# A change to a kernel

A Trainium2 kernel in Tile. Each change is traced through the code before it is run; then its result is given, and at the end why.

## The inputs

From the reference program:

~~~python
D_MODEL = 1024
BATCH = 1
SEQ = 1024
DEPTH = 1
DEC_BATCH = 1
DEC_SEQ = 256
PAST_LEN = 128
D_PLE = 256
D_CONV = D_MODEL // 2
D_RWKV = D_MODEL // 2
HEAD_SIZE = 64
N_HEADS = D_RWKV // HEAD_SIZE
LORA_W = 64
LORA_A = 64
LORA_G = 128
D_FF = 11 * D_MODEL // 4
NORM_EPS = 1e-6
GN_EPS = HEAD_SIZE * 1e-5
IN_SIZES = (D_CONV, D_CONV, D_CONV, D_RWKV, D_RWKV, D_RWKV,
            LORA_W + LORA_A, LORA_W + LORA_A, LORA_G, D_MODEL, D_MODEL)
IN_COLS = sum(IN_SIZES)
kernel_name = 'hybrid_bidir_conv_rwkv7_encoder'
_drawn_inputs = setup_inputs
def setup_inputs(seed: int = 0) -> dict:
    key = jax.random.key(seed)
    ks = iter(jax.random.split(key, 48))
    L = DEPTH
    def nrm(shape, scale):
        return scale * jax.random.normal(next(ks), shape, jnp.float32)
    def gain(shape):
        return 1.0 + nrm(shape, 0.05)
    return {
        'x_prompt': nrm((BATCH, SEQ, D_MODEL), 1.0),
        'x_sample': nrm((DEC_BATCH, DEC_SEQ, D_MODEL), 1.0),
        'p_prompt': nrm((DEPTH, BATCH, SEQ, D_PLE), 1.0),
        'p_sample': nrm((DEPTH, DEC_BATCH, DEC_SEQ, D_PLE), 1.0),
        'norm_mix_pre': gain((L, D_MODEL)),
        'norm_mix_post': gain((L, D_MODEL)),
        'norm_ffn_pre': gain((L, D_MODEL)),
        'norm_ffn_post': gain((L, D_MODEL)),
        'norm_ple_post': gain((L, D_MODEL)),
        'w_in': nrm((L, D_MODEL, IN_COLS), D_MODEL ** -0.5),
        'conv_w': nrm((L, 3, D_CONV), 3 ** -0.5),
        'conv_b': nrm((L, D_CONV), 0.02),
        'w_branch_a': nrm((L, D_CONV, D_MODEL), D_CONV ** -0.5),
        'shift_mu': jax.random.uniform(next(ks), (L, 2, LORA_W + LORA_A), jnp.float32, 0.2, 0.8),
        'decay_w0': -3.0 + nrm((L, 2, D_RWKV), 1.5),
        'decay_w2': nrm((L, 2, LORA_W, D_RWKV), 0.1),
        'iclr_a0': nrm((L, 2, D_RWKV), 0.5),
        'iclr_a2': nrm((L, 2, LORA_A, D_RWKV), LORA_A ** -0.5),
        'gate_g2': nrm((L, LORA_G, D_RWKV), LORA_G ** -0.5),
        'k_k': 0.85 + nrm((L, D_RWKV), 0.05),
        'k_a': 1.0 + nrm((L, D_RWKV), 0.05),
        'r_k': nrm((L, N_HEADS, HEAD_SIZE), 0.1),
        'gn_w': gain((L, D_RWKV)),
        'gn_b': nrm((L, D_RWKV), 0.02),
        'w_branch_b': nrm((L, D_RWKV, D_MODEL), D_RWKV ** -0.5),
        'w_out': nrm((L, D_MODEL, D_MODEL), D_MODEL ** -0.5),
        'w_up': nrm((L, D_MODEL, 2 * D_FF), D_MODEL ** -0.5),
        'ffn_conv_w': nrm((L, 3, 2 * D_FF), 3 ** -0.5),
        'ffn_conv_b': nrm((L, 2 * D_FF), 0.02),
        'w_down': nrm((L, D_FF, D_MODEL), D_FF ** -0.5),
        'w_ple': nrm((L, D_PLE, D_MODEL), D_PLE ** -0.5),
        'w_ple_gate': nrm((L, D_MODEL, D_MODEL), D_MODEL ** -0.5),
    }
def setup_inputs(seed=0):
    import zlib
    import numpy as np
    out = dict(_drawn_inputs(seed))
    spreads = {}
    factors = {'conv_b': 4.466,
     'decay_w2': 3.699,
     'k_k': 3.633,
     'k_a': 3.395,
     'gn_w': 3.322,
     'gn_b': 8.0,
     'ffn_conv_b': 3.845}
    for name, (base, spread) in spreads.items():
        noise = np.random.default_rng([zlib.crc32(name.encode()), seed]).standard_normal(out[name].shape)
        drawn = base * np.exp(spread * noise) if base else spread * noise
        out[name] = __import__('jax').numpy.asarray(drawn.astype(out[name].dtype))
    for name, factor in factors.items():
        out[name] = (out[name] * factor).astype(out[name].dtype)
    return out
~~~

## The kernel

This version passes the check below. Parts that the changes do not touch are left out, as marked.

~~~python
import numpy as np
import concourse.bass as bass
import concourse.tile as tile
from concourse import mybir
F32 = mybir.dt.float32
F32R = mybir.dt.float32r
AF = mybir.ActivationFunctionType
ALU = mybir.AluOpType
PSUM = bass.MemoryType.PSUM
DRAM = bass.MemoryType.DRAM
D = 1024
T = 1280
NT = 10
NCH = 20
DC = 512
FF = 2816
TTS = ((0, 512), (512, 512), (1024, 256))
SEQS = ((0, 1024), (1024, 256))
EXPC = float(np.exp(-0.5))
OFF = dict(hc=0, b=512, c=1024, r=1536, k=2048, v=2560, zf=3072, zb=3200, gd=3328,
           gc=3456, gr=4480)
C_ID = 0
# ... lines 23 to 50 left out
class B:
    def __init__(self, tc, I, O):
        self.tc, self.nc, self.I, self.O = tc, tc.nc, I, O
    def sb(self, pool, shape, dt=F32, tag=None, bufs=None):
        kw = {} if bufs is None else dict(bufs=bufs)
        return pool.tile(shape, dt, name=tag, tag=tag, **kw)
    def split(self, x, hi, lo, lo_eng=None):
# ... lines 58 to 60 left out
    def weight(self, pool, src, tag, bufs, lo_eng=None, raws=2, dma=None):
        nc = self.nc
        K, M = src.shape
        kt = K // 128
        raw = self.sb(pool, [128, kt, M], F32, "raw", raws)
        lo = self.sb(pool, [128, kt, M], F32R, tag + "l", bufs)
        hi = self.sb(pool, [128, kt, M], F32R, tag + "h", bufs)
# ... lines 68 to 100 left out
def build(tc, I, O, dbg=None, upto=99):
    b = B(tc, I, O)
    nc = tc.nc
    sb = b.sb
    V, A, G, PE, SP = nc.vector, nc.scalar, nc.gpsimd, nc.tensor, nc.sync
    def tok(name, i, n=1):
        if i < 8:
            return I[name + "_prompt"][0, i * 128:(i + n) * 128, :]
        return I[name + "_sample"][0, (i - 8) * 128:(i - 8 + n) * 128, :]
# ... lines 110 to 113 left out
        if dbg is not None and name in dbg:
            SP.dma_start(dbg[name], ap)
    open_pools = {}
    def pool(name, bufs=1, space=None, side=None):
        kw = {}
        if space is not None:
            kw["space"] = space
        if side is not None:
            kw["side"] = side
        cm = tc.tile_pool(name=name, bufs=bufs, **kw)
        p = cm.__enter__()
        open_pools[id(p)] = cm
        return p
    def close(*ps):
        for p in ps:
            open_pools.pop(id(p)).__exit__(None, None, None)
# ... lines 130 to 136 left out
    d_ob = dram([T, DC], "d_ob")
# ... lines 138 to 142 left out
    ident = cst[:, C_ID:C_ID + 128]
# ... lines 144 to 154 left out
    PE, V, A, G, SP = (Pin(e) for e in free)
    pmm = pool("pmm", 2, PSUM)
    pt = pool("pt", 2, PSUM)
    psm = pool("psm", 1, PSUM)
    wp = pool("wp", 1, side="right")
    wq = pool("wq", 1, side="right")
# ... lines 161 to 168 left out
        PE.matmul(out, sh, mh, start=k == 0, stop=False)
        PE.matmul(out, sh, ml, start=False, stop=False)
        PE.matmul(out, sl, mh, start=False, stop=k == last)
    sides = []
    soon = []
    def side(fs):
        sides.extend(fs)
# ... lines 176 to 180 left out
    class Block:
        parts, us, ahead, every = 1, 13.0, 4, 4
        def __init__(self, off, evac, begin=None, done=None):
            self.off, self.evac, self.begin, self.done = off, evac, begin, done
        def load(self, _):
            self.raw = sb(wp, [128, 8, 128], F32, "raw", 2)
            SP.dma_start(self.raw, w_in(self.off).rearrange("(k p) m -> p k m", p=128))
# ... lines 188 to 192 left out
        def units(self):
            hi, lo = self.w
# ... lines 195 to 197 left out
                ps = sb(pmm, [128, 512], F32, "mm")[:, 0:n]
# ... lines 199 to 204 left out
    class VBlock:
        parts, us, ahead, every = 2, 26.0, 44, 4
        def __init__(self, par):
            self.par, self.raw, self.w = par, [], []
        def load(self, kb):
            src = I["w_in"][0, :, OFF["v"]:OFF["v"] + DC].rearrange("(k p) (h q v) -> q k p h v", p=128, q=2, v=64)[self.par]
            raw = sb(wp, [128, 4, 256], F32, "raw", 2)
            for k in range(4):
                SP.dma_start(raw[:, k, :].rearrange("p (h v) -> p h v", v=64), src[kb * 4 + k])
            self.raw.append(raw)
        def split(self, kb):
            if kb == 0:
                hi, lo = sb(wp, [128, 4, 256], F32R, "wh", 2), sb(wp, [128, 4, 256], F32R, "wl", 2)
            elif self.par == 0:
                hi, lo = sb(wq, [128, 4, 256], F32R, "cvy"), sb(wq, [128, 4, 256], F32R, "cvp")
            else:
                hl = sb(wk, [128, 2, 4, 256], F32R, "ZL2")
                hi, lo = hl[:, 0], hl[:, 1]
# ... lines 223 to 226 left out
        def units(self):
            for i2 in range(5):
                ps = sb(pmm, [128, 2, 256], F32, "mm")
                for j in range(2):
                    tk = slice((2 * i2 + j) * 128, (2 * i2 + j + 1) * 128)
                    for k in range(8):
                        hi, lo = self.w[k // 4]
                        mm3(ps[:, j, :], (U[:, k, 0, tk], U[:, k, 1, tk]), (hi[:, k % 4, :], lo[:, k % 4, :]), k, 7)
                        yield 0.33
                vt = sb(wq, [128, 2, 256], F32, "gth", 2)
                A.copy(vt, ps)
                SP.dma_start(d_v[self.par, i2 * 256:(i2 + 1) * 256, :].rearrange("(j p) m -> p j m", p=128), vt)
    class Fill:
# ... lines 240 to 245 left out
        def load_next(self):
            if self.nl < len(self.q):
                x, p = self.q[self.nl]
                x.load(p)
                self.nl += 1
        def split_next(self):
            if self.ns < len(self.q):
                x, p = self.q[self.ns]
                yield from x.split(p)
                self.ns += 1
                self.load_next()
        def unit(self):
            if self.cur is None:
                self.cur = self.items[self.at].units()
                self.at += 1
                nxt = self.items[self.at].parts if self.at < len(self.items) else 0
                self.todo = [self.split_next() for _ in range(nxt)]
                self.n = 0
            t = next(self.cur, None)
            x = self.items[self.at - 1]
            if t is None:
                self.cur = None
                while self.todo:
# ... lines 269 to 271 left out
            if self.n >= x.ahead and self.n % x.every == 0 and self.todo:
                self.prepare()
            self.left -= t
            return t
        def prepare(self):
            if next(self.todo[0], self) is self:
                self.todo.pop(0)
        def run(self, us):
            self.debt += us
            while self.debt > 0:
                self.step()
        def step(self):
            t = self.unit()
            if t is not None:
                self.debt -= t
# ... lines 287 to 290 left out
        def until(self, n):
            while self.at < n or (self.at == n and self.cur is not None):
                self.step()
            self.debt = 0.0
    zs, ks, kks, kns, S1 = {}, {}, {}, {}, {}
    def z_block(d):
        def begin():
            S1["z"] = sb(p1, [128, 1284], F32, "t5", 3)
            for c in (0, 1025, 1026, 1283):
                G.memset(S1["z"][:, c:c + 1], 0.0)
        def ev(ps, t0, n, po):
            A.copy(S1["z"][:, po:po + n], ps)
        def done():
            z = S1["z"]
            zl, zh = sb(p1, [128, T], F32R, f"zl{d}"), sb(p1, [128, T], F32R, f"zh{d}")
            z32 = sb(p1, [128, T], F32, "o5", 4)
            fs = []
            for (s0, n), (po, _) in zip(SEQS, SEQP):
                sh = po - 1 if d == 0 else po + 1
                fs += [lambda s0=s0, n=n, po=po, sh=sh: V.tensor_tensor(z32[:, s0:s0 + n], z[:, sh:sh + n], z[:, po:po + n], ALU.subtract),
                       lambda s0=s0, n=n, po=po: V.scalar_tensor_tensor(z32[:, s0:s0 + n], z32[:, s0:s0 + n], pc("shift_mu", d), z[:, po:po + n], ALU.mult, ALU.add)]
            fs += [lambda: A.activation(z32[0:64, :], z32[0:64, :], AF.Tanh),
                   lambda: A.copy(zh, z32),
                   lambda: V.tensor_tensor(zl, z32, zh.bitcast(F32), ALU.subtract)]
            side(fs)
            zs[d] = (zh, zl)
        return Block(OFF["zf" if d == 0 else "zb"], ev, begin, done)
    def gd_block():
        def begin():
            S1["g32"] = sb(p1, [128, T], F32, "t5", 3)
        def ev(ps, t0, n, po):
            A.activation(S1["g32"][:, t0:t0 + n], ps, AF.Tanh, scale=0.5)
        def done():
            g = S1["g32"]
            gh, gl = sb(p1b, [128, T], F32R, "k", 2), sb(p1b, [128, T], F32R, "gl")
            S1["g"] = gh, gl
            side([lambda: V.tensor_scalar(g, g, 0.5, 0.5, ALU.mult, ALU.add),
                  lambda: A.copy(gh, g),
                  lambda: V.tensor_tensor(gl, g, gh.bitcast(F32), ALU.subtract)])
        return Block(OFF["gd"], ev, begin, done)
    def g_out(i):
        gh, gl = S1["g"]
        tk = slice(i * 128, (i + 1) * 128)
        ps = sb(pt, [128, DC], F32, "tp")
        mm3(ps, (gh[:, tk], gl[:, tk]), S1["g2"], 0, 0)
        gt = sb(wq, [128, DC], F32, "gth", 2)
        A.copy(gt, ps)
        SP.dma_start(d_g[:, tk, :].rearrange("q t m -> t q m"), gt.rearrange("t (q m) -> t q m", q=2))
    def k_block(hp):
        def begin():
            ks[hp] = sb(p1b, [128, T], F32, "k", 2)
        def ev(ps, t0, n, po):
            A.copy(ks[hp][:, t0:t0 + n], ps)
        def done():
            kk = kks[hp] = sb(p1b, [128, T], F32, "kk", 1)
            sq = S1["sq"] = sb(p1, [128, T], F32, "t5", 3)
            side([lambda: V.tensor_scalar(kk, ks[hp], pc("k_k", hp), None, ALU.mult),
# ... lines 348 to 350 left out
    def kk_norm(hp):
        ps = sb(psm, [128, 3 * 512], F32, "sm")
        for t0, n in TTS:
            PE.matmul(ps[:, t0:t0 + n], cs1[:, 1300:1428], S1["sq"][:, t0:t0 + n], start=True, stop=True)
        n2 = kns[hp] = sb(p1, [128, T], F32, "t5", 3)
        V.tensor_scalar(n2, ps[:, 0:T], 1e-24, None, ALU.max)
        side([lambda t=t: V.reciprocal(n2[:, t:t + 320], n2[:, t:t + 320]) for t in range(0, T, 320)])
        side([lambda: V.tensor_tensor(n2, n2, kks[hp], ALU.mult)])
    def r_block(hp):
        def begin():
            S1["r"] = sb(p1, [128, T], F32, "o5", 4)
        def ev(ps, t0, n, po):
            A.copy(S1["r"][:, t0:t0 + n], ps)
        def done():
            x = S1["r"]
            rk = S1["rk"] = sb(p1, [128, T], F32, "t5", 3)
            side([lambda: to_in(0, "r", hp, x),
                  lambda: V.scalar_tensor_tensor(rk, x, pc("r_k", hp), ks[hp], ALU.mult, ALU.mult)])
        return Block(OFF["r"] + hp * 128, ev, begin, done)
    def bonus(hp, i):
        if (hp, i) == (0, 0):
            S1["bn"] = sb(psm, [128, NT, 8], F32, "bn")
        PE.matmul(S1["bn"][:, i, hp:hp + 5:4], S1["rk"][:, i * 128:(i + 1) * 128], ind, start=True, stop=True)
        if (hp, i) == (3, NT - 1):
            V.tensor_copy(bon, S1["bn"])
    def lora(d, hp, which):
        hs, rows = slice(hp * 128, (hp + 1) * 128), slice(64 * which, 64 * which + 64)
        run_side()
        ps = sb(psm, [128, 3 * 512], F32, "sm")
        for t0, n in TTS:
            mm3(ps[:, t0:t0 + n], (lw[d][0][rows, hs], lw[d][1][rows, hs]), (zs[d][0][rows, t0:t0 + n], zs[d][1][rows, t0:t0 + n]), 0, 0)
        if which == 0:
            L = sb(p1, [128, NCH, 65], F32, "o5", 4)
            lo = 1 if d == 0 else 0
            z0 = 0 if d == 0 else 64
            G.memset(L[:, :, z0:z0 + 1], 0.0)
            A.activation(L[:, :, lo:lo + 64], ps[:, 0:T].rearrange("p (c t) -> p c t", t=64), AF.Tanh,
# ... lines 388 to 390 left out
            side([lambda: V.tensor_scalar(L[:, :, lo:lo + 64], L[:, :, lo:lo + 64], 1.0, None, ALU.add),
                  lambda: V.tensor_tensor_scan(Lv, cs1[:, 0:1300], Lv, 0.0, ALU.mult, ALU.add),
                  lambda: to_in(d, "L", hp, Lf, 130)])
        else:
            a = sb(p1, [128, T], F32, "o5", 4)
            kd = sb(p1, [128, T], F32, "o5", 4)
            A.activation(a, ps[:, 0:T], AF.Tanh, bias=half[:, 8 + 4 * d + hp:8 + 4 * d + hp + 1], scale=0.5)
            side([lambda: V.tensor_scalar(kd, a, half[:, 16 + hp:17 + hp], half[:, 20 + hp:21 + hp], ALU.mult, ALU.add),
                  lambda: G.tensor_tensor(kd, kd, ks[hp], ALU.mult),
# ... lines 400 to 404 left out
    def conv(i):
        def begin_hc():
            cv["p"] = sb(wq, [128, 1284], F32, "cvp")
            for c in (0, 1025, 1026, 1283):
                G.memset(cv["p"][:, c:c + 1], 0.0)
        def begin_b():
            p = cv["p"]
            y = cv["y"] = sb(wq, [128, 1284], F32, "cvy")
            soon.extend([lambda: V.tensor_scalar(y[:, 1:1283], p[:, 1:1283], pc("conv_w", 4 + i), pc("conv_b", i), ALU.mult, ALU.add),
                  lambda: V.scalar_tensor_tensor(y[:, 1:1283], p[:, 0:1282], pc("conv_w", i), y[:, 1:1283], ALU.mult, ALU.add),
                  lambda: V.scalar_tensor_tensor(y[:, 1:1283], p[:, 2:1284], pc("conv_w", 8 + i), y[:, 1:1283], ALU.mult, ALU.add)])
        def ev_hc(ps, t0, n, po):
            A.copy(cv["p"][:, po:po + n], ps)
        def ev_c(ps, t0, n, po):
            V.tensor_tensor(cv["p"][:, po:po + n], ps, cv["p"][:, po:po + n], ALU.mult)
        def ev_b(ps, t0, n, po):
            run_side(3, (soon,))
            V.tensor_tensor(cv["y"][:, po:po + n], ps, cv["y"][:, po:po + n], ALU.mult)
            SP.dma_start(d_yc[i * 128:(i + 1) * 128, t0:t0 + n], cv["y"][:, po:po + n])
        return [Block(OFF["hc"] + i * 128, ev_hc, begin_hc), Block(OFF["c"] + i * 128, ev_c),
                Block(OFF["b"] + i * 128, ev_b, begin_b)]
    def gate(which, j):
        def ev(ps, t0, n, po):
            t = sb(wq, [128, 512], F32, "gth", 2)
            A.activation(t[:, 0:n], ps, AF.Tanh, scale=0.5)
            SP.dma_start(d_th[which][j * 128:(j + 1) * 128, t0:t0 + n], t[:, 0:n])
        return Block(OFF["gc" if which == 0 else "gr"] + j * 128, ev)
    items = [z_block(0), z_block(1), gd_block()]
    for hp in range(4):
        items += [k_block(hp), r_block(hp)]
    items += [VBlock(0), VBlock(1)]
    for i in range(4):
        items += conv(i)
    for j in range(8):
        items += [gate(0, j), gate(1, j)]
    left = sum(x.us for x in items)
    first_branch = len(items)
    TAIL = 20.0
    MG, U2, xss = [], [], {}
    br = {}
    class Branch:
        parts, us, ahead, every = 1, 6.4, 2, 3
        def __init__(self, which, j):
            self.which, self.j = which, j
        def load(self, _):
            self.raw = sb(wp, [128, 4, 128], F32, "raw", 2)
            SP.dma_start(self.raw, I[("w_branch_a", "w_branch_b")[self.which]][0, :, self.j * 128:(self.j + 1) * 128].rearrange("(k p) m -> p k m", p=128))
        def split(self, _):
            self.w = sb(wp, [128, 4, 128], F32R, "wh", 2), sb(wp, [128, 4, 128], F32R, "wl", 2)
            A.copy(self.w[0], self.raw)
            yield
            V.tensor_tensor(self.w[1], self.raw, self.w[0].bitcast(F32), ALU.subtract)
        def gate(self):
            if self.which == 0:
                self.th = sb(ab, [128, T], F32, "aj", 3)
            else:
                self.th = sb(wq, [128, T], F32, ("cvp", "cvy")[self.j % 2])
            SP.dma_start(self.th, d_th[self.which][self.j * 128:(self.j + 1) * 128, :])
        def units(self):
            (hi, lo), th, j = self.w, self.th, self.j
            for q, (t0, n) in enumerate(TTS):
                xh, xl = br[self.which][q]
                ps = sb(pmm, [128, 512], F32, "mm")[:, 0:n]
                for k in range(4):
                    mm3(ps, (hi[:, k, :], lo[:, k, :]), (xh[:, k, :], xl[:, k, :]), k, 3)
                    yield n / 512 * 0.65
                t = th[:, t0:t0 + n]
                V.scalar_tensor_tensor(t, t, 1.0, ps, ALU.add, ALU.mult)
                if self.which == 1:
                    a, mh, ml = br["a", j].th[:, t0:t0 + n], MG[q][:, j, 0, :], MG[q][:, j, 1, :]
                    side([lambda t=t, a=a: V.tensor_tensor(t, t, a, ALU.add),
                          lambda t=t, mh=mh: A.copy(mh, t),
                          lambda t=t, mh=mh, ml=ml: V.tensor_tensor(ml, t, mh.bitcast(F32), ALU.subtract)])
            if self.which == 0:
                br["a", j] = self
            else:
                run_side()
                if j + 2 < 8:
                    br["i", 1, j + 2].gate()
                if j + 3 < 8:
                    br["i", 0, j + 3].gate()
    class Out:
        ahead, every = 4, 4
        def __init__(self, h, tiles, parts):
            self.h, self.tiles, self.parts, self.raw, self.us = h, tiles, parts, [], 0
        def load(self, p):
            raw = sb(wp, [128, 2, 512], F32, "raw", 2)
            SP.dma_start(raw, I["w_out"][0, p * 256:p * 256 + 256, self.h * 512:self.h * 512 + 512].rearrange("(k p) m -> p k m", p=128))
            self.raw.append(raw)
        def split(self, p):
            if p % 2 == 0:
                tg = ("yc", "ob")[self.h] + str(p // 2)
                br["wo", self.h, p // 2] = sb(ab, [128, 4, 512], F32R, tg + "h"), sb(ab, [128, 4, 512], F32R, tg + "l")
            hi, lo = (t[:, 2 * (p % 2):2 * (p % 2) + 2, :] for t in br["wo", self.h, p // 2])
            A.copy(hi, self.raw[p])
            yield
            V.tensor_tensor(lo, self.raw[p], hi.bitcast(F32), ALU.subtract)
        def units(self):
            for i in self.tiles:
                for h in ((self.h,) if self.parts else (0, 1)):
                    yield from half_out(i, h)
                    if not self.parts and turns.get(i):
                        yield from to_u2(turns[i][h])
    HALF = 3
    turns = {4: (0, 1), 5: (2, 3), 8: (4, 5), 9: (6, 7)}
    def half_out(i, h):
        q = min(i // 4, 2)
        tk = slice(i * 128 - TTS[q][0], (i + 1) * 128 - TTS[q][0])
        if i < HALF or h == 0:
            br["m", i] = sb(pm5, [128, 3 * 512], F32, "mm")
        hs = slice(h * 512, (h + 1) * 512)
        ps = br["m", i][:, hs]
        for k in range(8):
            hi, lo = br["wo", h, k // 4]
            mm3(ps, (MG[q][:, k, 0, tk], MG[q][:, k, 1, tk]), (hi[:, k % 4, :], lo[:, k % 4, :]), k, 7)
# ... lines 520 to 533 stand in the diff
        def root(nm, eps):
            ms, s = sb(wg, [128, 1], F32, nm + "ms", 2), sb(wg, [128, 1], F32, nm + "s", 2)
            V.tensor_scalar(ms, S[nm], 1.0 / D, eps, ALU.mult, ALU.add)
            A.activation(s, ms, AF.Sqrt)
            S[nm] = ms, s
        def scaled(nm, src, g):
            rs = b.newton(wg, *S[nm], 1, nm, V)
            V.scalar_tensor_tensor(xs, src, rs, g, ALU.mult, ALU.mult)
# ... lines 542 to 552 stand in the diff
        q = min(i // 4, 2)
        if q == len(U2):
            U2.append(sb(gp, [128, 8, 2, TTS[q][1]], F32R, f"MG{q}"))
        tk = slice(i * 128 - TTS[q][0], (i + 1) * 128 - TTS[q][0])
        for j in range(2):
            ps = sb(pmm, [128, 4, 128], F32, "mm")
            for k in range(4):
                PE.transpose(ps[:, k, :], xss[i][:, (4 * j + k) * 128:(4 * j + k + 1) * 128], ident)
                yield 0.11
            uh = U2[q][:, 4 * j:4 * j + 4, 0, tk]
            A.copy(uh, ps)
            V.tensor_tensor(U2[q][:, 4 * j:4 * j + 4, 1, tk], ps, uh.bitcast(F32), ALU.subtract)
    for j in range(8):
        for which in range(2):
            br["i", which, j] = Branch(which, j)
    order = [(0, 0), (0, 1)] + [x for j in range(8) for x in ((1, j), (0, j + 2)) if x[1] < 8]
    items += [br["i", w, j] for w, j in order]
    first_out = len(items)
    items += [Out(0, range(HALF), 4), Out(1, range(HALF), 4)]
    for i in range(HALF, NT):
        items.append(Out(1, (i,), 0))
    fill = Fill(items, left)
    go = fill.run
    p0 = pool("p0", 1, side="right")
    gmix = sb(p0, [128, D], F32, "gmix")
    prow = sb(p0, [48, 128], F32, "prow")
    pcol = sb(cp, [128, 48], F32, "pcol")
    PC, at = {}, 0
    X0 = {}
    def load_x0(i):
        if i < NT:
            X0[i] = sb(p0, [128, D], F32, "x", 4)
            SP.dma_start(X0[i], tok("x", i))
    def stats(i):
        xs = S1["xs", i] = sb(p0, [128, D], F32, "xs", 2)
        ss = sb(p0, [128, 1], F32, "ss", 2)
        A.activation(xs, X0[i], AF.Square, accum_out=ss)
        ms = S1["ms", i] = sb(p0, [128, 1], F32, "ms", 2)
        V.tensor_scalar(ms, ss, 1.0 / D, 1e-6, ALU.mult, ALU.add)
        s = S1["s", i] = sb(p0, [128, 1], F32, "s", 2)
        A.activation(s, ms, AF.Sqrt)
    def scale(i):
        rs = b.newton(p0, S1["ms", i], S1["s", i], 1, "n0", V)
        V.scalar_tensor_tensor(S1["xs", i], X0[i], rs, gmix, ALU.mult, ALU.mult)
    for i in range(4):
        load_x0(i)
        if i == 0:
            SP.dma_start(gmix, I["norm_mix_pre"].broadcast_to((128, D)))
        if i == 1:
            SP.dma_start(cst, I["consts"][:, 0:C_EARLY])
    fill.load_next()
    for name, n in (("conv_w", 12), ("conv_b", 4), ("shift_mu", 2), ("decay_w0", 8),
# ... lines 605 to 607 left out
        SP.dma_start(prow[at:at + n, :], flat.rearrange("(r p) -> r p", p=128))
        PC[name] = at
        at += n
    pc = lambda name, i: pcol[:, PC[name] + i:PC[name] + i + 1]
    half = sb(cp, [128, 24], F32, "half")
    fill.load_next()
    lw, smalls = [], []
    def small(name, parts):
        raw = sb(p0, [128, DC], F32, "sm", 2)
        for dst, src in parts(raw):
            SP.dma_start(dst, src)
        smalls.append((name, raw))
# ... lines 620 to 623 left out
    for i in range(NT):
        load_x0(i + 4)
        if i + 1 < NT:
            stats(i + 1)
        pss = []
        for j in range(2):
            ps = sb(pt, [128, 4, 128], F32, "tp")
            for k in range(4):
                PE.transpose(ps[:, k, :], S1["xs", i][:, (4 * j + k) * 128:(4 * j + k + 1) * 128], ident)
            uh = U[:, 4 * j:4 * j + 4, 0, i * 128:(i + 1) * 128]
            A.copy(uh, ps)
            pss.append((ps, uh))
        if i + 1 < NT:
            scale(i + 1)
        for j, (ps, uh) in enumerate(pss):
            V.tensor_tensor(U[:, 4 * j:4 * j + 4, 1, i * 128:(i + 1) * 128], ps, uh.bitcast(F32), ALU.subtract)
        if i == 1:
            for _ in fill.split_next():
                pass
        if i == 3:
            ps = sb(pt, [128, 4, 128], F32, "tp")
            PE.transpose(ps[:, 0, 0:at], prow[0:at, :], ident[0:at, 0:at])
            V.tensor_copy(pcol[:, 0:at], ps[:, 0, 0:at])
# ... lines 647 to 649 left out
        if i in (7, 8, 9):
            name, raw = smalls[i - 7]
            hi, lo = sb(p1, [128, DC], F32R, name + "h"), sb(p1, [128, DC], F32R, name + "l")
            A.copy(hi, raw)
            V.tensor_tensor(lo, raw, hi.bitcast(F32), ALU.subtract)
            lw.append((hi, lo))
# ... lines 656 to 658 left out
        go((0, 0, 0, 0, 1.3, 1.3, 1.3, 1.2, 2.5, 2.5)[i])
    S1["g2"] = lw[2]
    close(p0)
    p1b = pool("p1b", 1, side="right")
    cs1 = sb(p1b, [128, C_WI - C_EARLY], F32, "cs1")
    SP.dma_start(cs1, I["consts"][:, C_EARLY:C_WI])
    def mix(n, jobs, lead=0.0):
        go(lead)
        run_side()
        for j in jobs:
            j()
            go((12.0 - lead) / len(jobs))
        fill.until(n + 1)
    def rates(hp):
        js = [lambda i=i: bonus(hp, i) for i in range(NT)]
# ... lines 674 to 676 left out
    fill.until(3)
    mix(3, [lambda i=i: g_out(i) for i in range(NT)], 3.0)
# ... lines 679 to 682 left out
    go(1.0)
    for j in rates(3):
        j()
        go(0.8)
    run_side()
    close(p1b, p1, psm, pt)
    pg = pool("pg", 2, PSUM)
    pa = pool("pa", 1, PSUM)
    wg = pool("wg", 1, side="right")
    wk = pool("wk", 1, side="right")
# ... lines 693 to 702 left out
    halves = [slice(0, 64), slice(64, 128)]
    def load_x(n):
# ... lines 705 to 708 left out
        for src, x in ((d_in[d], slice(0, 386)), (d_kr, slice(386, 642))):
# ... lines 710 to 717 left out
    def a_prep(n):
# ... lines 719 to 721 left out
        S = st[n]
        ld = {nm: S["X"][:, :, lo:hi].rearrange("p h (c t) -> p h c t", c=2) for nm, (lo, hi) in IN.items()}
        inc, prv = (slice(1, 65), slice(0, 64)) if d == 0 else (slice(0, 64), slice(1, 65))
# ... lines 725 to 727 left out
        L = LS[n % 3]
# ... lines 729 to 732 left out
        fs = [lambda: A.activation(u4(Pi), ld["L"][:, :, :, inc], AF.Exp, scale=EXPC / 2),
              lambda: A.activation(u4(P), ld["L"], AF.Exp, scale=-EXPC / 2)]
        for par in range(2):
            rw, co, qo = halves[par], par * 64, (1 - par) * 64
            fs += [lambda rw=rw, co=co: V.tensor_tensor(u4(K[rw, :, co:co + 64]), ld["nb"][rw], u4(Pi[rw]), ALU.mult),
                   lambda rw=rw, qo=qo: V.tensor_tensor(u4(K[rw, :, qo:qo + 64]), ld["kd"][rw], u4(Pi[rw]), ALU.mult),
                   lambda rw=rw, par=par: V.tensor_tensor(u4(L[rw, par]), ld["kk"][rw], u4(P[rw, :, prv]), ALU.mult)]
        fs.append(lambda: V.tensor_tensor(u4(L[:, 2]), ld["r"], u4(P[:, :, inc]), ALU.mult))
        fs.append(lambda: load_x(n + 1))
        return fs
    def a_gram(n, par, h):
        d, g = steps[n]
        S = st[n]
# ... lines 746 to 749 left out
        ps = sb(pg, [128, 4, 128], F32, "g")
        us = slice(4 * h, 4 * h + 4)
        for u in range(4):
            PE.matmul(ps[:, u, :], K[rw, 4 * h + u, :], L[rw, par::2 - par, 4 * h + u, :], start=True, stop=True)
        cc, qc = slice(0, 64), slice(64, 128)
# ... lines 755 to 764 left out
        ps = sb(pg, [128, 8, 64], F32, "g")
# ... lines 766 to 774 left out
        S = st[n]
# ... lines 776 to 794 left out
        S = st[n]
# ... lines 796 to 810 left out
        Dm = st[n]["D"] = sb(wk, [128, 8, 32], F32, "Dm", 1)
# ... lines 812 to 815 left out
        S = st[n]
        c1, c2, r1, r2 = quads(d)
        ps = sb(pa, [128, 8, 32], F32, "x")
# ... lines 819 to 826 left out
        S, Mt = st[n], MT[n % 2]
        c1, c2, r1, r2 = quads(d)
        ps = sb(pa, [128, 8, 32], F32, "x")
# ... lines 830 to 836 left out
    def c_p1(n, ci):
        S, c = st[n], chunks(n)[ci]
        SV, L = S["SV"], LS[n % 3]
# ... lines 840 to 858 left out
    def c_sa(n, ci):
        S, c = st[n], chunks(n)[ci]
        SV, Mt = S["SV"], MT[n % 2]
        ps2 = sb(pa, [128, 4, 64], F32, "p1")
        for par in range(2):
            rw = halves[par]
            for hp in range(4):
                PE.matmul(ps2[rw, hp, :], Mt[rw, 2 * hp + c, :], S["R"][rw, hp, :], start=True, stop=True)
        A.copy(SV[0:64, c, 0], ps2[0:64])
        V.tensor_copy(SV[64:128, c, 1], ps2[64:128])
    def c_z(n, ci):
        d, g = steps[n]
        S, order = st[n], chunks(n)
# ... lines 872 to 874 left out
        if not (ci == 1 and n in (7, 9, 17, 19)):
            ps3 = sb(pa, [128, 4, 64], F32, "p3")
            nSV, nc_ = (SV, order[1]) if ci == 0 else (st[n + 1]["SV"], chunks(n + 1)[0])
            for par in range(2):
                rw, co = halves[par], par * 64
                for hp in range(4):
                    PE.matmul(ps3[rw, hp, :], Zl[:, par, 2 * hp + c, co:co + 64], SV[:, c, par, hp, :], start=True, stop=True)
# ... lines 882 to 885 left out
        for par in range(2):
            ow, qo = halves[1 - par], (1 - par) * 64
            for hp in range(4):
                PE.matmul(psy[ow, hp, :], Zl[:, par, 2 * hp + c, qo:qo + 64], SV[:, c, par, hp, :], start=False, stop=hp == 3, skip_group_check=True)
        if ci == 0:
            S["Y"] = sb(wk, [128, 2, 4, 64], F32, "Y", 1)
        A.copy(S["Y"][:, c], psy)
# ... lines 893 to 895 left out
    gnw, gnb = sb(wg, [128, DC], F32, "gnw"), sb(wg, [128, DC], F32, "gnb")
    for t, nm in ((gnw, "gn_w"), (gnb, "gn_b")):
# ... lines 898 to 900 left out
    def gn_load(g):
        tk = slice(g * 128, (g + 1) * 128)
        ya, yb = sb(wq, [128, 2, DC], F32, "cvp"), sb(wq, [128, 2, DC], F32, "cvy")
        t4 = ya[:, 0], ya[:, 1], yb[:, 0], yb[:, 1]
        for t, src in zip(t4, (d_y[0], d_y[1], d_v, d_g)):
            SP.dma_start(t.rearrange("t (q m) -> t q m", q=2), src[:, tk, :].rearrange("q t m -> t q m"))
        return t4
    def group_norm(g, t4):
        tk = slice(g * 128, (g + 1) * 128)
        y, y2, v, q = t4
        h8 = lambda t: t.rearrange("p (h v) -> p h v", v=64)
        bc = lambda t: t.unsqueeze(2).broadcast_to((128, 8, 64))
        V.tensor_tensor(y, y, y2, ALU.add)
        yield
        mean = sb(wg, [128, 8], F32, "gm", 2)
        V.tensor_reduce(mean, h8(y), mybir.AxisListType.X, ALU.add)
        V.tensor_scalar(mean, mean, 1.0 / 64, None, ALU.mult)
        yield
        V.tensor_tensor(h8(y), h8(y), bc(mean), ALU.subtract)
        A.activation(y2, y, AF.Square)
        yield
        yield
        var = sb(wg, [128, 8], F32, "gv", 2)
        V.tensor_reduce(var, h8(y2), mybir.AxisListType.X, ALU.add)
        V.tensor_scalar(var, var, 1.0 / 64, 64e-5, ALU.mult, ALU.add)
        s = sb(wg, [128, 8], F32, "grs")
        A.activation(s, var, AF.Sqrt)
        V.tensor_tensor(h8(v), h8(v), bc(bon[:, g, :]), ALU.mult)
        yield
        rs = b.newton(wg, var, s, 8, "gr", V)
        yield
        V.tensor_tensor(h8(y), h8(y), bc(rs), ALU.mult)
        yield
        V.tensor_tensor(y, y, gnw, ALU.mult)
        yield
        V.tensor_tensor(y, y, gnb, ALU.add)
        yield
        V.tensor_tensor(y, y, v, ALU.add)
        yield
        pq = lambda t: t.rearrange("t (p h v) -> t p h v", p=2, v=64)
        V.tensor_tensor(y2.rearrange("t (h p v) -> t p h v", p=2, v=64), pq(y), pq(q), ALU.mult)
        SP.dma_start(d_ob[tk, :], y2)
    load_x(0)
    go(18.0)
    side(a_prep(0))
    run_side()
    go(5.0)
    for par in range(2):
        for h in range(2):
            a_gram(0, par, h)
            go(0.6)
    load_u(0)
    b_inv(0)
    for par in range(2):
        a_t(0, par)
        go(0.6)
    side(a_prep(1))
    go(11.0)
    run_side()
    for par in range(2):
        for h in range(2):
            a_gram(1, par, h)
            go(0.6)
    load_u(1)
    for par in range(2):
        a_t(1, par)
        go(0.6)
    go(8.0)
    b_back(0)
    b_inv(1)
    side(a_prep(2))
    go(10.0)
    b_d(0)
    b_x2(0)
    go(2.0)
    b_m21(0)
    fill.until(13)
    load_v(0)
    load_v(1)
    go(4.0)
    gn = iter(())
    def gap(us, g=0):
        k = max(1, round(us / 0.8))
        for _ in range(k):
            fill.run(us * share / k)
            if g:
                next(gn, None)
    for n in range(N):
        share = max(0.0, fill.left - TAIL) / (N - n) / 18.6
# ... lines 990 to 997 left out
        if n >= 11:
            gn = group_norm(gl_g, gl_t)
# ... lines 1000 to 1022 left out
        side(a_prep(n + 3))
        gap(4.2)
        if nx:
            b_x2(n + 1)
        gap(1.5, 1)
        if nx:
            b_m21(n + 1)
        gap(0.9, 1)
        for _ in gn:
            pass
        if n >= 10:
            gl_g = steps[n][1]
            gl_t = gn_load(gl_g)
    close(wk, pa, pg)
    pt = pool("pt3", 2, PSUM)
    ab = pool("ab", 1, side="right")
    pair = lambda nm, n: (sb(ab, [128, 4, n], F32R, nm + "h"), sb(ab, [128, 4, n], F32R, nm + "l"))
    br[0] = [pair(f"yc{q}", n) for q, (t0, n) in enumerate(TTS)]
    br[1] = [pair(f"ob{q}", n) for q, (t0, n) in enumerate(TTS)]
    def stage_yc(i):
        yc = sb(ab, [128, T], F32, "aj", 3)
        SP.dma_start(yc, d_yc[i * 128:(i + 1) * 128, :])
        fs = []
        for q, (t0, n) in enumerate(TTS):
            fs += [lambda q=q, t0=t0, n=n: A.copy(br[0][q][0][:, i, :], yc[:, t0:t0 + n]),
                   lambda q=q, t0=t0, n=n: V.tensor_tensor(br[0][q][1][:, i, :], yc[:, t0:t0 + n], br[0][q][0][:, i, :].bitcast(F32), ALU.subtract)]
        return fs
    def rest(gen):
        return [lambda: next(gen, None) for _ in range(12)]
    print("TAIL", fill.left, fill.at, first_branch, fill.debt)
    ycs = [stage_yc(i) for i in range(3)]
    go(4.0)
# ... lines 1055 to 1061 stand in the diff
    gp = pool("gp", 1, side="left")
# ... lines 1063 to 1090 stand in the diff
    fill.until(first_out - 1)
    SP.dma_start(gpost, I["norm_mix_post"].broadcast_to((128, D)))
    SP.dma_start(gffn, I["norm_ffn_pre"].broadcast_to((128, D)))
# ... lines 1094 to 1099 stand in the diff
    for i in (8, 9):
        for _ in to_u2(i):
            pass
    PE, V, A, G, SP = free
    dump("x1", d_x1)
    close(ab, wg, wq)
    pm, pd = pm5, pmm
    fp = pool("fp", 1, side="left")
    p5 = pool("p5", 1, side="right")
    fr = sb(wp, [128, 2, 128], F32, "raw", 2)
    fw = I["ffn_conv_w"][0].rearrange("a (r p) -> (a r) p", p=128)
    SP.dma_start(fr[:, 0, :], fw[0:128])
    SP.dma_start(fr[0:4, 1, :], fw[128:132])
    SP.dma_start(fr[4:48, 1, :], I["ffn_conv_b"][0].rearrange("(r p) -> r p", p=128))
    ps = sb(pd, [128, 512], F32, "mm")
    PE.transpose(ps[:, 0:128], fr[:, 0, :], ident)
    PE.transpose(ps[:, 128:176], fr[0:48, 1, :], ident[0:48, 0:48])
    V.tensor_copy(fcol, ps[:, 0:176])
    f = sb(fp, [128, NT, D], F32, "f")
    NK = FF // 128
    def up_block(cb):
        hi, lo = b.weight(wp, I["w_up"][0, :, cb * 128:(cb + 1) * 128], "w", 2, G)
        ps = sb(pm, [128, 3 * 512], F32, "mm")
        for q, (t0, n) in enumerate(TTS):
            b.mm3(ps[:, t0:t0 + n], 8, lambda k: (hi[:, k, :], lo[:, k, :]),
                  lambda k: (U2[q][:, k, 0, :], U2[q][:, k, 1, :]))
        h = sb(p5, [128, T], F32, "h", 3)
        A.activation(h, ps[:, 0:T], AF.Identity, scale=fcol[:, 44 + cb:45 + cb], bias=fcol[:, 132 + cb:133 + cb])
        for s0, n in SEQS:
            V.scalar_tensor_tensor(h[:, s0 + 1:s0 + n], ps[:, s0:s0 + n - 1], fcol[:, cb:cb + 1], h[:, s0 + 1:s0 + n], ALU.mult, ALU.add)
            V.scalar_tensor_tensor(h[:, s0:s0 + n - 1], ps[:, s0 + 1:s0 + n], fcol[:, 88 + cb:89 + cb], h[:, s0:s0 + n - 1], ALU.mult, ALU.add)
        return h
    def up(g):
        acts = []
        for kb in (2 * g, 2 * g + 1):
# ... lines 1135 to 1137 left out
            ac = sb(fp, [128, 2, T], F32R, "act", 4)
            V.tensor_tensor(hg, hg, hv, ALU.mult)
            b.split(hg, ac[:, 0, :], ac[:, 1, :])
            acts.append(ac)
        return acts
    def w_down(g, tags, pw):
        wds = []
        for kb in (2 * g, 2 * g + 1):
            lo, hi = sb(pw, [128, D], F32R, tags[0], 2), sb(pw, [128, D], F32R, tags[1], 2)
            raw = sb(p5, [128, D], F32, "raw")
            SP.dma_start(raw, I["w_down"][0, kb * 128:(kb + 1) * 128, :])
            b.split(raw, hi, lo, G)
            wds.append((hi, lo))
        return wds
    def down(g, i, acts, wds):
        tk = slice(i * 128, (i + 1) * 128)
        for h in range(2):
            hs = slice(h * 512, (h + 1) * 512)
            ps = sb(pd, [128, 512], F32, "mm")
            b.mm3(ps, 2, lambda k: (acts[k][:, 0, tk], acts[k][:, 1, tk]), lambda k: (wds[k][0][:, hs], wds[k][1][:, hs]))
            if g == 0:
                A.copy(f[:, i, hs], ps)
            else:
                V.tensor_tensor(f[:, i, hs], f[:, i, hs], ps, ALU.add)
    NG = NK // 2
    acts = {0: up(0)}
    for g in range(NG):
        if g + 1 < NG:
            wds = w_down(g, ("wdl", "wdh"), p5)
            acts[g + 1] = up(g + 1)
            for i in range(NT):
                down(g, i, acts[g], wds)
    close(pm)
    wds = w_down(NG - 1, ("wl", "wh"), wp)
    pm = pool("pm6", 1, PSUM)
    WG = []
    for h in range(2):
        w = sb(gp, [128, 8, 2, 512], F32R, f"MG{h}")
        for k in range(0, 8, 2):
            raw = sb(wp, [128, D], F32, "raw", 2).rearrange("p (k m) -> p k m", k=2)
            SP.dma_start(raw, I["w_ple_gate"][0, k * 128:(k + 2) * 128, h * 512:(h + 1) * 512].rearrange("(k p) m -> p k m", p=128))
            b.split(raw, w[:, k:k + 2, 0, :], w[:, k:k + 2, 1, :], G)
        WG.append(w)
    wpe = sb(gp, [128, 2, 2, D], F32R, "MG2")
    for k in range(2):
        raw = sb(wp, [128, D], F32, "raw", 2)
        SP.dma_start(raw, I["w_ple"][0, k * 128:(k + 1) * 128, :])
        b.split(raw, wpe[:, 0, k, :], wpe[:, 1, k, :], G)
    gf, gl = sb(p5, [128, D], F32, "wdh", 2), sb(p5, [128, D], F32, "wdh", 2)
    SP.dma_start(gf, I["norm_ffn_post"].broadcast_to((128, D)))
    SP.dma_start(gl, I["norm_ple_post"].broadcast_to((128, D)))
    PE, V, A, G, SP = (Pin(e) for e in free)
    M = {}
    toks = lambda i: slice(i * 128, (i + 1) * 128)
# ... lines 1192 to 1194 left out
    def p6_load(i):
        if i < NT:
# ... lines 1197 to 1199 left out
            m["x"] = sb(p5, [128, D], F32, "h", 3)
            SP.dma_start(m["x"], d_x1[toks(i), :])
    def squares(i, nm, x):
        ss = M[i][nm] = sb(fp, [128, 1], F32, nm + "ss", 2)
        A.activation(sb(p5, [128, D], F32, "raw"), x, AF.Square, accum_out=ss)
    def root(i, nm, eps):
        ms, s = sb(fp, [128, 1], F32, nm + "ms", 2), sb(fp, [128, 1], F32, nm + "s", 2)
        V.tensor_scalar(ms, M[i][nm], 1.0 / D, eps, ALU.mult, ALU.add)
        A.activation(s, ms, AF.Sqrt)
        M[i][nm] = ms, s
# ... lines 1210 to 1213 left out
    def transposed(src, nk, dst):
        for j in range(0, nk, 4):
            n = min(4, nk - j)
            ps = sb(pm, [128, 4, 128], F32, "tp", 2)[:, 0:n]
            for k in range(n):
                PE.transpose(ps[:, k, :], src[:, (j + k) * 128:(j + k + 1) * 128], ident)
            A.copy(dst[:, j:j + n, 0, :], ps)
            V.tensor_tensor(dst[:, j:j + n, 1, :], ps, dst[:, j:j + n, 0, :].bitcast(F32), ALU.subtract)
# ... lines 1222 to 1226 left out
    def gated(i):
        xT = M[i]["xT"]
        t = M[i]["t"] = sb(p5, [128, D], F32, "h", 3)
# ... lines 1230 to 1233 left out
    def embedded(i):
        pT, t = M[i]["pT"], M[i]["t"]
        for h in range(2):
            hs = slice(h * 512, (h + 1) * 512)
            ps = sb(pm, [128, 512], F32, f"p{h}")
            prod(ps, 2, lambda k: (pT[:, k, 0, :], pT[:, k, 1, :]), lambda k: (wpe[:, 0, k, hs], wpe[:, 1, k, hs]))
            V.scalar_tensor_tensor(t[:, hs], t[:, hs], 1.0, ps, ALU.add, ALU.mult)
# ... lines 1241 to 1245 left out
    def last_down(i):
        tk, pss = toks(i), []
        for h in range(2):
            ps = sb(pd, [128, 512], F32, "mm")
            prod(ps, 2, lambda k: (acts[NG - 1][k][:, 0, tk], acts[NG - 1][k][:, 1, tk]),
                 lambda k: (wds[k][0][:, h * 512:(h + 1) * 512], wds[k][1][:, h * 512:(h + 1) * 512]))
            pss.append(ps)
        return pss
    def add_down(i, pss):
        for h, ps in enumerate(pss):
            hs = slice(h * 512, (h + 1) * 512)
            V.tensor_tensor(f[:, i, hs], f[:, i, hs], ps, ALU.add)
    p6_load(0)
    for i in range(2):
        add_down(i, last_down(i))
        if i == 0:
            squares(0, "n3", f[:, 0, :])
            root(0, "n3", 1e-6)
# ... lines 1264 to 1266 left out
    for i in range(NT + 1):
        pss = last_down(i + 2) if i + 2 < NT else []
        if i + 1 < NT:
            squares(i + 1, "n3", f[:, i + 1, :])
            root(i + 1, "n3", 1e-6)
        if i > 0:
            squares(i - 1, "n4", M[i - 1]["t"])
            root(i - 1, "n4", 4e-6)
        if i + 1 < NT:
# ... lines 1276 to 1280 left out
        if i < NT:
            gated(i)
        if i + 1 < NT:
            turn(i + 1)
        if i < NT:
            embedded(i)
    close(p5, wp, fp, gp, pm, pd, cp, dr)
# ... lines 1288 to 1294 left out
def kernel(**inputs):
    import concourse.bacc as bacc
    from concourse.bass_utils import run_bass_kernel_spmd
    nc = bacc.Bacc("TRN2", target_bir_lowering=False, num_devices=1, dynamic_dma_scratch_size=SCRATCH)
    arrays, I, O = {}, {}, {}
    for name in _INS:
        a = np.ascontiguousarray(inputs[name])
        arrays[f"in_{name}"] = a
        I[name] = nc.dram_tensor(f"in_{name}", a.shape, mybir.dt.from_np(a.dtype), kind="ExternalInput").ap()
    c = constants()
    arrays["in_consts"] = c
    I["consts"] = nc.dram_tensor("in_consts", c.shape, F32, kind="ExternalInput").ap()
# ... lines 1307 to 1312 left out
~~~

## The check

Each version is built for the chip and then run in the instruction-level simulator with its race detector on. The run must end, and the outputs must be finite and agree with the reference within bounds. A version can fail by a data race, a semaphore race, a deadlock, NaN or inf, wrong values, a read of memory that it has not written, or a refusal by the build. The simulator fills memory that was never written with NaN and refuses most reads of bytes that still belong to an earlier tile. Tile gives a tile its slot at its first write; tiles of one tag take their slots in the order in which the code first writes them, while other ready work may be reordered; a deadlock over slots is found when the kernel is built. The race detector takes semaphore waits and drains, with what follows from them, as order. Queue order serves between TensorE's matmuls and transposes, except in the row-tile case below; on another engine it does not order a compute instruction's write after an earlier compute instruction's read, whatever the distance. It also counts as data races, when nothing orders them, two engines on one PSUM bank and 32-partition quadrant, reads included; two matmuls from different row tiles of one tiling mode into one bank and quadrant; and two Pool instructions in which different Q7 cores both read or both write the same 16 partitions, the cores being counted from each operand's start partition. A wait on an engine's compute instruction covers its earlier compute instructions. Most reads of SBUF or PSUM bytes last written under another tensor's name are refused, padding included.

## Change 1, to the kernel above

~~~diff
--- before.py
+++ after.py
@@ -520,14 +520,14 @@
             yield 0.65
         if h == 0:
             xss[i] = sb(*((ab, [128, D], F32, "aj", 3) if i % 5 < 3 else (wq, [128, D], F32, ("cvp", "cvy")[i % 5 - 3])))
-        A.copy(xss[i][:, hs], ps)
+        G.tensor_copy(xss[i][:, hs], ps)
         if h == 1:
             side(x1(i))
+    def load_res(i):
+        br["x", i] = sb(ab, [128, D], F32, ("ob2h", "ob2l")[i % 2])
+        SP.dma_start(br["x", i], tok("x", i))
     def x1(i):
         xs, S = xss[i], {}
-        def load():
-            S["x"] = sb(ab, [128, D], F32, ("ob2h", "ob2l")[i % 2])
-            SP.dma_start(S["x"], tok("x", i))
         def squares(nm, src):
             S[nm] = sb(wg, [128, 1], F32, nm + "ss", 2)
             A.activation(br["junk"], src, AF.Square, accum_out=S[nm])
@@ -542,11 +542,15 @@
         def store():
             SP.dma_start(d_x1[i * 128:(i + 1) * 128, :], S["x"])
             br["x1", i] = True
-        return [load, lambda: squares("n1", xs), lambda: root("n1", 4e-6),
+        def load():
+            if i + 2 < NT:
+                load_res(i + 2)
+        S["x"] = br["x", i]
+        return [lambda: squares("n1", xs), lambda: root("n1", 4e-6),
                 lambda: scaled("n1", xs, gpost),
                 lambda: V.tensor_tensor(S["x"], S["x"], xs, ALU.add),
                 lambda: squares("n2", S["x"]), lambda: root("n2", 1e-6),
-                lambda: scaled("n2", S["x"], gffn), store]
+                lambda: scaled("n2", S["x"], gffn), store, load]
     def to_u2(i):
         while ("x1", i) not in br:
             run_side(1)
@@ -1055,7 +1059,28 @@
     side(rest(group_norm(gl_g, gl_t)))
     for fs in ycs:
         side(fs)
-    side([lambda: side(stage_yc(3))])
+    side([lambda: side(stage_yc(3) + [lambda: load_ob(0, 4)])])
+    obs = {}
+    def load_ob(i, n):
+        while n > 0:
+            if i < 4:
+                o = sb(ab, [128, T], F32, "aj", 3)
+                w, ts = 2, (o[:, 0:512], o[:, 512:1024])
+            else:
+                w, ts = 1, (sb(wq, [128, DC], F32, "gth", 2) if i in (6, 7) else sb(wg, [128, DC], F32, ("gnw", "gnb")[i % 2]),)
+            for j, t in enumerate(ts):
+                SP.dma_start(t, d_ob[(i + j) * 128:(i + j + 1) * 128, :])
+                obs[i + j] = t
+            i, n = i + w, n - w
+    def stage_ob(i):
+        q = min(i // 4, 2)
+        tk = slice(i * 128 - TTS[q][0], (i + 1) * 128 - TTS[q][0])
+        ps = sb(pt, [128, 4, 128], F32, "tp")
+        for k in range(4):
+            PE.transpose(ps[:, k, :], obs[i][:, k * 128:(k + 1) * 128], ident)
+        hi, lo = (t[:, :, tk] for t in br[1][q])
+        A.copy(hi, ps)
+        V.tensor_tensor(lo, ps, hi.bitcast(F32), ALU.subtract)
     fill.until(first_branch)
     run_side()
     close(up)
@@ -1063,28 +1088,17 @@
     fcol = sb(gp, [128, 176], F32, "fcol")
     MG += [sb(gp, [128, 8, 2, n], F32R, f"MG{q}") for q, (t0, n) in enumerate(TTS)]
     br["i", 0, 0].gate()
-    obs = {}
-    def load_ob(i):
-        if i < NT:
-            obs[i] = sb(wq, [128, DC], F32, "gth", 2) if i % 4 < 2 else sb(wg, [128, DC], F32, ("gnw", "gnb")[i % 2])
-            SP.dma_start(obs[i], d_ob[i * 128:(i + 1) * 128, :])
-    def stage_ob(i):
-        q = min(i // 4, 2)
-        tk = slice(i * 128 - TTS[q][0], (i + 1) * 128 - TTS[q][0])
-        ps = sb(pt, [128, 4, 128], F32, "tp")
-        for k in range(4):
-            PE.transpose(ps[:, k, :], obs[i][:, k * 128:(k + 1) * 128], ident)
-        load_ob(i + 4)
-        hi, lo = (t[:, :, tk] for t in br[1][q])
-        A.copy(hi, ps)
-        V.tensor_tensor(lo, ps, hi.bitcast(F32), ALU.subtract)
-    for i in range(4):
-        load_ob(i)
-    for w, j in ((0, 1), (0, 2), (1, 0), (1, 1)):
+    load_ob(4, 4)
+    for w, j in ((1, 0), (1, 1)):
         br["i", w, j].gate()
-    go(3.0)
     for i in range(NT):
         stage_ob(i)
+        if i == 1:
+            br["i", 0, 1].gate()
+        if i == 3:
+            br["i", 0, 2].gate()
+        if i == 5:
+            load_ob(8, 2)
         go(0.9)
     fill.until(first_out - 4)
     gpost, gffn = sb(ab, [128, D], F32, "yc2h"), sb(ab, [128, D], F32, "yc2l")
@@ -1094,6 +1108,8 @@
     fill.until(first_out)
     close(pt)
     pm5 = pool("pm5", 2, PSUM)
+    for i in range(2):
+        load_res(i)
     br["junk"] = sb(wp, [128, D], F32, "wh", 2)
     fill.until(len(items))
     run_side()
~~~

### Trace

1. Hunks in order.
 - `half_out`: `A.copy(xss[i][:, hs], ps)` becomes `G.tensor_copy(xss[i][:, hs], ps)`. It touches the pm5 tag "mm" tile and an "aj", "cvp" or "cvy" tile.
 - `load_res(i)` is new. It takes tag "ob2h" or "ob2l" of ab and loads the x rows. The `load` in `x1` used to do this.
 - `x1`: `S["x"] = br["x", i]` is bound when `x1` is called. The new `load` is last in the list and fetches i + 2.
 - Side list: `stage_yc(3)` is followed by `load_ob(0, 4)`. `load_ob` and `stage_ob` move up.
 - `load_ob(i, n)`: tiles 0 to 3 go pairwise in "aj". Tiles 6 and 7 use "gth". Tiles 4, 5, 8 and 9 use "gnw" and "gnb".
 - The staging loop: `load_ob(4, 4)`, gates (1,0) and (1,1) first, gates (0,1) and (0,2) after tiles 1 and 3, `load_ob(8, 2)` after tile 5. `go(3.0)` is gone.
 - After pm5 opens, `load_res(0)` and `load_res(1)`.

2. The engine change in `half_out`. Which memory does `ps` lie in? The lines are `br["m", i] = sb(pm5, [128, 3 * 512], F32, "mm")` and `ps = br["m", i][:, hs]`, and the pool is `pm5 = pool("pm5", 2, PSUM)`. `pool` sets `kw["space"] = space`, so the tile is in PSUM. The eight `mm3` calls before the copy write it, and TensorE writes only to PSUM. So the source operand of the new copy is a PSUM address.

3. Which engine is `G`? `V, A, G, PE, SP = nc.vector, nc.scalar, nc.gpsimd, nc.tensor, nc.sync` binds it. Later `PE, V, A, G, SP = (Pin(e) for e in free)` wraps it. The text of `Pin` and of `free` is left out. The unpacking keeps the names in place, and `PE, V, A, G, SP = free` after `to_u2` gives the same order back. The other printed `G` calls agree with the Pool engine on SBUF: `G.memset(L[:, :, z0:z0 + 1], 0.0)` with L from p1, and `G.tensor_tensor(kd, kd, ks[hp], ALU.mult)` with both from p1 and p1b. Nothing printed gives `G` a PSUM operand. It is not `nc.any` either, so no routing moves the copy to another engine.

4. Is the operand legal? The Trainium skill's page "PSUM — Partial Sum Buffer" states that GpSimd can neither read nor write PSUM, and that any GpSimd operation with a PSUM operand fails the back end's verifier. The first trip is i = 0, h = 0: `half_out(0, 0)` from `Out(0, range(HALF), 4)` emits a Pool copy from columns 0:512 of the pm5 tile into `xss[0]`. Middle trip: i = 5, h = 1, columns 512:1024, same form. Last trip: i = 9, h = 1, same form. Twenty such instructions are emitted with no condition in front of them. The instruction is therefore illegal on every schedule, and the refusal comes before any simulation.

5. The "aj" ring with three slots. First writes in code order: yc0, yc1, yc2, yc3, pair (0,1), pair (2,3), gate (0,0), gate (0,1), gate (0,2). Gate (0,0) takes the slot of yc3, whose splits run in the side list before the pairs. Gate (0,1) takes the slot of pair (0,1), last read by `stage_ob(1)`, and is issued at `if i == 1` after it. Gate (0,2) takes pair (2,3) after `stage_ob(3)`. No later read remains behind a reuse, and the ring turns. Shapes are [128, 1280], and the pair uses columns 0 to 1023.

6. "gnw", "gnb" and "gth". `load_ob(4, 4)` walks i = 4 (gnw), 5 (gnb), 6 and 7 (gth), with w = 1. Does an earlier reader of gnw remain? The last `group_norm` is queued by `side(rest(group_norm(gl_g, gl_t)))`; it needs eleven `next` calls and twelve are queued. `run_side()` before `close(up)` stands between them. `load_ob(8, 2)` reuses gnw and gnb after `stage_ob(5)` has read tiles 4 and 5. All ten `obs` entries exist before their `stage_ob`.

7. Are `d_ob` rows written before `load_ob(0, 4)` reads them? That lambda is queued after the `rest` list and the ycs, and each group's store precedes it in code order. Tile derives the read-after-write edge on `d_ob`. The lambda names `load_ob`, which is assigned below the `side` call, as is the `obs` that `load_ob` fills; `side` only does `sides.extend(fs)`, so no call is made at that line. This place is sound on the printed lines.

8. `load_res` and the ob2 tags. Old holders are `br[1][2]`, [128, 4, 256] F32R, 4 KiB per partition, and the new tile is [128, 1024] F32, the same size. The `Branch` items read them up to `first_out`, and `fill.until(first_out)` comes first. `Out.split` uses yc0, yc1, ob0 and ob1 only, so no clash. `load_res(2)` takes the slot of tile 0 after `store` of tile 0 in that tile's list.

9. Does `br["x", 2]` exist when `x1(2)` is called? `load_res(2)` runs from the last entry of tile 0's list, after ten side entries counting `load` itself: nine before and one for it would be ten. Correction: the list is squares, root, scaled, add, squares, root, scaled, store, load, so nine entries. `x1(2)` is called at the end of `half_out(2, 1)`, sixteen `mm3` steps after `half_out(0, 1)`. How many side entries each step drains is in left-out lines, so this stays open. If the key were missing, tracing would stop with a KeyError, which is also not a run of the kernel.

10. Weighing. The ring reuse and the queued loads hold on the printed lines, and the `br["x", 2]` timing is open. The certain fault is `G.tensor_copy(xss[i][:, hs], ps)`: a Pool instruction whose source is a PSUM tile, emitted for every i and h. It ranks first because it needs no particular schedule and is met while the kernel is built. The forecast is a refusal by the build over an operand that the engine cannot reach.

Verdict before the run: the build refuses it (chance of passing: 2 in 100).

### Result

The version was refused by the build.

~~~text
ValueError: I-13203 (InstTensorCopy): ins[0], tensor 'mm_13171', is in PSUM, which the Pool engine (nc.gpsimd) cannot read or write, and the compiler refuses it. Issue this instruction on nc.vector or nc.scalar, or give it a tensor in SBUF
  line 264, in unit: t = next(self.cur, None)
  line 505, in units: yield from half_out(i, h)
  line 523, in half_out: G.tensor_copy(xss[i][:, hs], ps)
  line 153, in <lambda>: return lambda *a, **k: tc.keep_in_program_order(f(*a, **k))
~~~

## Trying a fix

Step 4 of the trace already found this fault. The refused InstTensorCopy I-13203 is its Pool copy at line 523, and the source 'mm_13171' is the pm5 "mm" tile. A repair has to supply an engine that reads PSUM; ScalarE did so before the change.

~~~diff
--- before.py
+++ after.py
@@ -521,5 +521,5 @@
         if h == 0:
             xss[i] = sb(*((ab, [128, D], F32, "aj", 3) if i % 5 < 3 else (wq, [128, D], F32, ("cvp", "cvy")[i % 5 - 3])))
-        G.tensor_copy(xss[i][:, hs], ps)
+        A.copy(xss[i][:, hs], ps)
         if h == 1:
             side(x1(i))
~~~

A ScalarE copy may read the PSUM tile and write the SBUF tile, so all twenty copies become legal, and no tile is added. The early loads and the new staging order stay. The remaining risk is step 9: `x1(2)` needs the key ("x", 2) after only sixteen matmul steps, with nine side entries to drain first. The drain rate is left out but is likely sufficient, so a pass is expected. Chance of passing: 85 in 100.

The patched version passed the check.

The run confirms that the one-line patch cures the refusal, and that the early loads and the new staging order stand beside it in the simulator, not on a chip. No order is added. The patch gives up the move of this copy off ScalarE. `V.tensor_copy` on the same line would also reach both memories, but no run tried it. The likely drain rate in the forecast was a guess at left-out lines.

## Why change 1 failed

The Trainium skill's PSUM page gives the rule that decides the case: GpSimd can neither read nor write PSUM, while ScalarE and VectorE can. The source's pool and the issuing engine settle it together, whatever the schedule or the slots. Before the change, `A.copy(xss[i][:, hs], ps)` issued this copy on ScalarE, which can read PSUM.

On a chip. The build refuses this version, so no program exists and nothing reaches a chip.

The trace in hindsight. The forecast was right. Steps 2 to 4 decided it: the pool of `ps` is PSUM, `G` is the Pool engine, and the copy stands under no condition. Twenty copies is right: ten tiles by two halves.

Step 9 first counts ten side entries and then corrects itself to nine, which is the true count.

Step 3 left the text of `Pin` unseen; the message, which names `nc.gpsimd`, settles that doubt. Step 9's doubt about `br["x", 2]` rested on left-out lines, and the refusal came before `x1(2)`. The patched version keeps that lookup and the list that feeds it, and it passed, so the key exists in time.

To carry over. When a change moves an instruction to another engine, find the pool of each of its operands, inputs and output alike, and check that the new engine can reach that memory; GpSimd can neither read nor write PSUM.
